# A change to a kernel

A Trainium2 kernel in raw Bass. Each change is traced through the code before it is run; then its result is given, and at the end why.

## The inputs

From the reference program:

~~~python
D_MODEL = 1024
BATCH = 1
SEQ = 256
DEPTH = 1
N_MEM = 256
GDN_HEADS = 4
GDN_DK = 128
GDN_DV = 128
GDN_CONV = 4
GDN_CHUNK = 64
DIFF_HEADS = 4
DIFF_DQK = 64
DIFF_DV = 2 * DIFF_DQK
Q_BLOCK = 128
XA_HEADS = 4
XA_DH = D_MODEL // XA_HEADS
N_EXPERTS = 32
TOP_K = 4
D_FF = D_MODEL
SWIGLU_ALPHA = 1.702
SWIGLU_LIMIT = 7.0
MOE_BLOCK = 128
LN_EPS = 1e-5
RMS_EPS = 1e-6
DEEPNORM_ALPHA = (2 * DEPTH) ** 0.25
DEEPNORM_BETA = (8 * DEPTH) ** -0.25
GDN_QK_W = GDN_HEADS * GDN_DK
GDN_V_W = GDN_HEADS * GDN_DV
DIFF_QK_W = DIFF_HEADS * 2 * DIFF_DQK
DIFF_V_W = DIFF_HEADS * DIFF_DV
MIX_WIDTH = GDN_V_W + DIFF_V_W
IN_SIZES = (GDN_QK_W, GDN_QK_W, GDN_V_W, GDN_V_W, GDN_HEADS, GDN_HEADS, DIFF_QK_W, DIFF_QK_W, DIFF_V_W)
IN_COLS = sum(IN_SIZES)
kernel_name = 'hybrid_gdn_diffattn_memxattn_moe_deepnorm'
~~~

The reference program's inputs, by name, type and shape:

~~~text
x: float32 [1, 256, 1024]
mem: float32 [1, 256, 1024]
w_in: float32 [1, 1024, 3592]
gdn_conv_w: float32 [1, 4, 1, 1536]
gdn_a_log: float32 [1, 4]
gdn_dt_bias: float32 [1, 4]
gdn_norm_w: float32 [1, 128]
diff_lq1: float32 [1, 64]
diff_lk1: float32 [1, 64]
diff_lq2: float32 [1, 64]
diff_lk2: float32 [1, 64]
diff_norm_w: float32 [1, 128]
w_out: float32 [1, 1024, 1024]
ln1_g: float32 [1, 1024]
ln1_b: float32 [1, 1024]
xa_wq: float32 [1, 1024, 1024]
xa_wk: float32 [1, 1024, 1024]
xa_wv: float32 [1, 1024, 1024]
xa_wo: float32 [1, 1024, 1024]
ln2_g: float32 [1, 1024]
ln2_b: float32 [1, 1024]
router_w: float32 [1, 1024, 32]
router_b: float32 [1, 32]
exp_w_gate: float32 [1, 32, 1024, 1024]
exp_b_gate: float32 [1, 32, 1024]
exp_w_up: float32 [1, 32, 1024, 1024]
exp_b_up: float32 [1, 32, 1024]
exp_w_down: float32 [1, 32, 1024, 1024]
exp_b_down: float32 [1, 32, 1024]
ln3_g: float32 [1, 1024]
ln3_b: float32 [1, 1024]
~~~

## The kernel

This version passes the check below. Parts that the changes do not touch are left out, as marked.

~~~python
from contextlib import ExitStack
import numpy as np
import concourse.bass as bass
from concourse import mybir
F32 = mybir.dt.float32
I32 = mybir.dt.int32
ALU = mybir.AluOpType
ACT = mybir.ActivationFunctionType
AX_X = mybir.AxisListType.X
P = 128
D_MODEL = 1024
SEQ = 256
TB = SEQ // P
# ... lines 14 to 26 left out
FIRST_LEVEL = 5
DIFF_D = 64
DIFF_SCALE = DIFF_D ** -0.5
LAMBDA_INIT = 0.8 - 0.6
XA_SCALE = 256 ** -0.5
NEG = -3.0e38
N_EXPERTS = 32
# ... lines 34 to 48 stand in the diff
    out = np.zeros((P, K_END), np.float32)
    out[:, K_ID:K_ID + P] = r == c
    out[:, K_UT:K_UT + P] = r <= c
    out[:, K_US:K_US + P] = r < c
    out[:, K_ONE:K_ONE + P] = 1.0
    future = np.where(c > r, NEG, 0.0)
# ... lines 55 to 60 stand in the diff
    eye[:] = np.arange(32)[None, None, :] == 8 * (r % 4)[:, :, None] + np.arange(8)[None, :, None]
    out[:, K_SOLVE + S_BLOCK:K_SOLVE + S_BLOCK + 4] = r // 32 == np.arange(4)[None, :]
    for level in range(FIRST_LEVEL, LEVELS):
        at = K_SOLVE + S_LEVT + P * (level - FIRST_LEVEL)
        out[:, at:at + P] = below(c, r, 1 << level)
# ... lines 66 to 70 left out
def unit_table():
# ... lines 72 to 78 left out
    for level in range(FIRST_LEVEL, LEVELS):
        u += [(f"M{level}_0", "A"), (f"M{level}_1", "A")]
        for g in range(TB):
            if level < LEVELS - 1:
                u += [(f"X{level}_{g}", "D")]
            u += [(f"XT{level}_{g}", "D")]
        u += LEVEL_FILL[level]
    u += [("U0", "A"), ("U1", "A"), ("WT", "A"), ("sc2_0", "D"), ("sc2_1", "D"), ("S", "A"), ("O0", "A"), ("aT1", "A")]
# ... lines 87 to 94 left out
    u += [("rt0", "D"), ("x2T3", "A"), ("rt1", "D"), ("acc0", "kept"), ("pos", "D"), ("acc1", "kept"), ("xg0", "A")]
# ... lines 96 to 98 left out
UNIT_AT = {name: i for i, (name, _) in enumerate(UNITS)}
N_UNITS = len(UNITS)
LAST_USE = {"xgT0": "pos", "cum": "rt1", "etab": "x2T3", "GT": "etab"}
def bank_at(name):
    while name in LAST_USE:
# ... lines 104 to 107 left out
def emptied(name):
    at = UNIT_AT[name]
    engine = UNITS[at][1]
    return engine, sum(e == engine for _, e in UNITS[:at + 1])
# ... lines 112 to 118 left out
N_ATT = len(ATTENTION_LOADS)
SLOTS = 6
G0, U0, G1, U1, D0, D1 = range(6)
ROLE_INPUT = ["exp_w_gate", "exp_w_up", "exp_w_gate", "exp_w_up", "exp_w_down", "exp_w_down"]
ROLE_FOLLOWS = [13, 14, 11, 12, 15, 16]
ROLE_RELEASES = [13, 13, 15, 15, 16, 17]
ROLE_SLOT = [i % SLOTS for i in ROLE_FOLLOWS]
SLOT_COLS = 4 * D_MODEL
ROLE_EARLIER = [sum(i % SLOTS == s for i in range(N_ATT)) for s in ROLE_SLOT]
def trunk_kernel(nc, d, out):
    ctx = ExitStack()
    with ctx:
        def sb(name, cols, dt=F32, rows=P):
            return ctx.enter_context(nc.sbuf_tensor(name, [rows, cols], dt))
        def sem(name):
            return ctx.enter_context(nc.semaphore(name))
        main_cols = [("ring", SLOTS * SLOT_COLS),
                     ("conv_out", CONV_CHUNKS * SEQ), ("sz", TB * 512),
                     ("memT_mem", KC * SEQ), ("mem_mem", TB * D_MODEL),
                     ("km", KC * SEQ), ("vm", TB * D_MODEL),
                     ("dqk", KC * SEQ), ("dv", TB * 512), ("lt_mem", 1024),
                     ("kv_mem", 2048), ("xT_mem", KC * SEQ),
                     ("ln_mem", 2 * D_MODEL), ("m1_mem", 1024), ("at_mem", 1024),
                     ("x_sb", TB * D_MODEL),
                     ("tail_mem", 1024),
                     ("conv_in", CONV_CHUNKS * (SEQ + PAD))]
        main = sb("main", sum(cols for _, cols in main_cols))
# ... lines 146 to 149 left out
        (ring, conv_out, sz, memT_mem, mem_mem, km, vm, dqk, dv, lt_mem, kv_mem, xT_mem, ln_mem, m1_mem, at_mem, x_sb,
         tail_mem, conv_in) = (region[n] for n, _ in main_cols)
        odd_slot = {G0: start["conv_out"], U0: start["dqk"], G1: start["memT_mem"], U1: start["km"],
                    D0: start["kv_mem"], D1: start["ln_mem"]}
# ... lines 154 to 161 stand in the diff
        mem3 = mem_mem[:, :].rearrange("p (b n) -> p b n", b=TB)
        memT = memT_mem[:, :].rearrange("p (k t) -> p k t", k=KC)
        cin = conv_in[:, :].rearrange("p (c t) -> p c t", c=CONV_CHUNKS)
        cout = conv_out[:, :].rearrange("p (c t) -> p c t", c=CONV_CHUNKS)
        qn, kn, vT = cout[:, 0:4, :], cout[:, 4:8, :], cout[:, 8:12, :]
        def pairs(mem, at, n=PAIRS):
            return mem[:, at:at + n * P].rearrange("p (g s) -> p g s", g=n)
        Dm, DT, L = pairs(conv_in, 0), pairs(conv_in, 1024), pairs(conv_in, 2048)
        X, XT, u_sb = Dm, DT, L
        wT, S_sb = pairs(conv_in, 0, 4), pairs(conv_in, 512, 4)
# ... lines 172 to 188 left out
        oT = conv_in[:, 0:2048].rearrange("p (k t) -> p k t", k=KC)
        ident = kst[:, K_ID:K_ID + P]
        upper = kst[:, K_UT:K_UT + P]
        strict = kst[:, K_US:K_US + P]
# ... lines 193 to 198 stand in the diff
        factor = conv_out[:, 0:1024].rearrange("p (r k) -> p r k", r=32)
        products = conv_out[:, 1024:1280]
        diag, diag_X, diag_XT = (conv_out[:, 256 * i:256 * (i + 1)].rearrange("p (g c) -> p g c", g=PAIRS) for i in (5, 6, 7))
        ln_g, ln_b = ln_mem[:, 0:D_MODEL], ln_mem[:, D_MODEL:2 * D_MODEL]
        ln3_at = ROLE_SLOT[G0] * SLOT_COLS
        ln3_g, ln3_b = ring[:, ln3_at:ln3_at + D_MODEL], ring[:, ln3_at + D_MODEL:ln3_at + 2 * D_MODEL]
        at = [0]
        def take(n):
            at[0] += n
            return small[:, at[0] - n:at[0]]
        columns = take(80)
        convw = columns[:, 0:48]
        gcol1, bcol1, gcol2, bcol2 = (columns[:, 48 + 8 * i:56 + 8 * i] for i in range(4))
        ba = take(16)
        beta = take(8)
        g_log = take(8)
        gcum = take(8)
        eg = take(8)
        begs = take(8)
        tails = take(8)
        sp_a, sp_b, sp_c = take(8), take(8), take(8)
        a_log, dt_b = take(4), take(4)
        lamv = take(4)
        neglam = take(1)
        rs16 = take(16)
        stat_mx, stat_nb, stat_l, stat_r = take(8), take(8), take(8), take(8)
        bn = take(12)
        mv = take(2)
        rstd = take(1)
        bn_fin = [bn, take(12)]
        mv_fin = [mv, take(2)]
        rstd_fin = [rstd, take(1)]
        shift_fin = take(1)
        offset = take(1)
# ... lines 233 to 243 stand in the diff
            return v.unsqueeze(1).broadcast_to([P, n, k])
        columns_raw = sz[0:80, 0:128]
# ... lines 246 to 258 stand in the diff
        biased_w3 = at_mem[:, 0:KC * N_EXPERTS].rearrange("p (k e) -> p k e", k=KC)
        router_sums = at_mem[:, 256:256 + 2 * N_EXPERTS]
        x2T = [mem.rearrange("p (k t) -> p k t", k=KC) for mem in (at_mem, m1_mem)]
        xgT = conv_in[:, 2304:2560].rearrange("p (v h u s) -> p v h u s", v=2, h=2, u=2)
        gselT = conv_in[:, 2560:2816]
        gpad = conv_in[:, 2816:3072].rearrange("p (b c e) -> p b c e", b=TB, c=2)
        gsel = conv_in[:, 2816:3072].rearrange("p (b c s) -> p b c s", b=TB, c=4)
        gsel_rows = conv_in[:, 2816:3072].rearrange("p (b s) -> p b s", b=TB)
        y_sb = tail_mem[:, 0:512]
        ebias = tail_mem[:, 512:1024].rearrange("p (w n) -> p w n", w=2)
        hT = kst[:, K_UT:K_UT + 256].rearrange("p (j f s) -> p j f s", j=4, f=2)
# ... lines 270 to 276 stand in the diff
        acc = [[bank(f"acc{2 * b + h}") for h in range(2)] for b in range(TB)]
        gu_bank, xgT_bank = bank("xg0"), bank("xgT0")
        guT_bank = y_bank = bank("etab")
        xg_bank = gselT_bank = bank("cum")
        unit_filled = sem("unit_filled")
        act_emptied = sem("act_emptied")
        dve_emptied = sem("dve_emptied")
        ring_full = [sem(f"ring_full{s}") for s in range(SLOTS)]
        odd_full = [sem(f"odd_full{role}") for role in range(6)]
# ... lines 286 to 289 left out
        ld_const, ld_lev, ld_mem, ld_vec, ld_ba = (sem(n) for n in ("ld_const", "ld_lev", "ld_mem", "ld_vec", "ld_ba"))
        ba_zero, ba_picked = sem("ba_zero"), sem("ba_picked")
        ba_parted, ba_copied = sem("ba_parted"), sem("ba_copied")
        ld_ln = sem("ld_ln")
        y_zero = sem("y_zero")
# ... lines 295 to 300 stand in the diff
        silu_ready = sem("silu_ready")
        sq_ready = sem("sq_ready")
        exp_ready = sem("exp_ready")
# ... lines 304 to 327 left out
        cnt_ready = sem("cnt_ready")
# ... lines 329 to 344 left out
        def wait_emptied(eng, name):
            engine, count = emptied(name)
            eng.wait_ge(act_emptied if engine == "A" else dve_emptied, count)
        block = ctx.enter_context(nc.Block())
        @block.sync
        def _(sp):
            for h in range(2):
                sp.dma_start(x3[:, 0, h * HALF:(h + 1) * HALF], d["x"][0, 0:P, h * HALF:(h + 1) * HALF]).then_inc(ld_x[h], 16)
            for k in range(4):
                sp.dma_start(slots[0][:, k, :], d["w_in"][0, k * P:(k + 1) * P, C_QK:C_QK + 1024])\
                    .then_inc(ring_full[0] if k == 3 else ld_first[k], 16)
            def load_needed_later():
                sp.dma_start(kst[:, K_ID + P:N_CONST], d["consts"][:, K_ID + P:N_CONST]).then_inc(ld_const, 16)
                for i, name in enumerate(["diff_lq1", "diff_lk1", "diff_lq2", "diff_lk2"]):
# ... lines 359 to 365 stand in the diff
                if i == 0:
                    continue
                if i == SLOTS:
                    load_needed_later()
                if i >= SLOTS:
                    sp.wait_ge(ring_used, i - SLOTS + 1)
                src = d[name][0, :, col:col + cols].rearrange("(k p) n -> p k n", p=P)
                if half is None:
                    dst = ring[:, (i % SLOTS) * 4096:(i % SLOTS + 1) * 4096].rearrange("p (k n) -> p k n", k=KC)
# ... lines 375 to 382 stand in the diff
                src = w[bass.ds(e, 1), h, :, :].rearrange("e p n -> p (e n)")
                sp.dma_start(dst, src).then_inc(odd_full[role] if odd else ring_full[ROLE_SLOT[role]], 16)
            def load_first(role):
                sp.wait_ge(ring_used, ROLE_RELEASES[role])
                load_role(role, 0, odd=False)
            sp.wait_ge(mix_ready, 4)
            load_role(G0, 1, odd=True)
            load_first(G0)
            load_first(U0)
            sp.wait_ge(unit_filled, UNIT_AT["xs3"] + 1)
            load_role(U0, 1, odd=True)
            load_first(G1)
            load_first(U1)
            sp.wait_ge(unit_filled, UNIT_AT["oT3"] + 1)
            load_role(G1, 1, odd=True)
            load_role(U1, 1, odd=True)
            load_role(D0, 1, odd=True)
            load_first(D0)
            load_first(D1)
# ... lines 402 to 421 stand in the diff
            sp.wait_ge(gu0_used, blocks_through(N_EXPERTS - 2))
            sp.dma_start(ln3_g, d["ln3_g"][0:1, :].partition_broadcast(P)).then_inc(ld_ln, 16)
            sp.dma_start(ln3_b, d["ln3_b"][0:1, :].partition_broadcast(P)).then_inc(ld_ln, 16)
            for h in range(2):
                cols = slice(h * HALF, (h + 1) * HALF)
                sp.wait_ge(fin_out, h + 1)
                sp.dma_start(out[0, 0:P, cols], x3[:, 0, cols]).then_inc(out_stored, 16)
            sp.wait_ge(out_stored, 64)
        @block.gpsimd
        def _(pool):
# ... lines 432 to 440 left out
            pool.affine_select(out=Dm, in_=Dm, pattern=[[0, PAIRS], [-1, P]], compare_op=ALU.is_gt, fill=0.0,
                               base=0, channel_multiplier=1).then_inc(dec_ready, 1)
            pool.wait_ge(dec_exp, 2)
            pool.affine_select(out=DT, in_=DT, pattern=[[0, PAIRS], [1, P]], compare_op=ALU.is_ge, fill=0.0,
# ... lines 445 to 455 left out
            pool.wait_ge(ld_lev, 16)
            for level in range(FIRST_LEVEL, LEVELS):
                if level == FIRST_LEVEL:
                    wait_emptied(pool, "vtok1")
                else:
                    pool.wait_ge(unit_filled, UNIT_AT[f"M{level - 1}_1"] + 1)
# ... lines 462 to 475 left out
            pool.tensor_tensor(x3[:, 1, :], x3[:, 1, :], ln_b, ALU.add).then_inc(ln_ready, 1)
# ... lines 477 to 482 left out
            pool.tensor_tensor(x3[:, 1, 0:HALF], x3[:, 1, 0:HALF], ln_b[:, 0:HALF], ALU.add).then_inc(ln_ready, 1)
            pool.sem_inc(y_copied, 1)
            pool.sem_inc(gselT_ready, 1)
            root(8, rstd_fin[0])
            root(9, rstd_fin[1])
            for h in range(2):
                cols = slice(h * HALF, (h + 1) * HALF)
                pool.wait_ge(fin_in, h + 1)
                pool.tensor_tensor(x3[:, 0, cols], x3[:, 0, cols], ln3_b[:, cols], ALU.add).then_inc(fin_out, 1)
        @block.scalar
        def _(act):
            act.dma_start(ident, d["consts"][:, K_ID:K_ID + P]).then_inc(ld_ident, 16)
            for h in range(2):
                act.dma_start(x3[:, 1, h * HALF:(h + 1) * HALF], d["x"][0, P:SEQ, h * HALF:(h + 1) * HALF]).then_inc(ld_x[2 + h], 16)
# ... lines 497 to 597 left out
            for level in range(FIRST_LEVEL, LEVELS):
                for g in range(TB):
                    empty(f"M{level}_{g}", M1[:, 4 * g:4 * g + 4, :], as3(4))
# ... lines 601 to 630 left out
            for w, n in enumerate(["exp_b_gate", "exp_b_up"]):
                act.dma_start(m1_mem[0:2 * N_EXPERTS, HALF * w:HALF * (w + 1)],
# ... lines 633 to 655 left out
            load_gains("ln2")
            cross_exp(3)
            act.wait_ge(y_zero, 1)
            for h in range(2):
# ... lines 660 to 665 stand in the diff
            empty_pT(1)
            empty_vm(3)
            empty_pT(2)
            empty_oT(0)
# ... lines 670 to 683 left out
            act.activation(expl, expl, ACT.Exp).then_inc(rt_exp, 1)
# ... lines 685 to 699 left out
            blocks = act.value_load(itab[0:1, T_CUM + N_EXPERTS - 1:T_CUM + N_EXPERTS], min_val=N_EXPERTS, max_val=MAX_BLOCKS)
# ... lines 701 to 707 left out
            for h in range(2):
                cols = slice(h * HALF, (h + 1) * HALF)
                act.wait_ge(out_ready, h + 1)
                act.dma_start(out[0, P:SEQ, cols], x3[:, 1, cols]).then_inc(out_stored, 16)
        @block.tensor
        def _(pe):
# ... lines 714 to 721 left out
            def arrived(i):
                pe.wait_ge(ring_full[i % SLOTS], 16 * (i // SLOTS + 1))
# ... lines 724 to 729 left out
            def channel_major(name, w, chunks, src):
                ps = begin(name)
                for j, c in enumerate(chunks):
                    for k in range(KC):
                        last = pe.matmul(ps[:, j * SEQ:(j + 1) * SEQ], w(k)[:, c * P:(c + 1) * P], src[:, k, :],
# ... lines 735 to 746 left out
            def used_up(n, after):
                pe.wait_ge(unit_filled, UNIT_AT[after] + 1)
                pe.sem_inc(ring_used, n)
# ... lines 750 to 757 left out
            for k in range(KC // 2):
# ... lines 759 to 762 left out
                for i in range(4):
                    ps = begin(f"qk{i}") if k == 0 else bank(f"qk{i}")
                    pe.matmul(ps[:, 0:SEQ], w(k)[:, 2 * i * P:(2 * i + 1) * P], xT[:, k, :], start=(k == 0), stop=False)
# ... lines 766 to 803 left out
            pe.matmul(ps[:, 0:PAIRS], upper, g_log, start=True, stop=True).then_inc(unit_filled, 1)
# ... lines 805 to 810 left out
            for i in range(4):
                pe.wait_ge(sq_ready, i + 1)
                ps = begin(f"ss{i}")
                pe.matmul(ps[:, :], ones, sq_mem[:, 512 * i:512 * (i + 1)], start=True, stop=True).then_inc(unit_filled, 1)
# ... lines 815 to 998 left out
            def cross_out(h):
# ... lines 1000 to 1003 left out
                for j in range(2):
                    for m in range(2):
                        c = 2 * h + j
                        last = pe.matmul(ps[:, j * SEQ:(j + 1) * SEQ], vm3[:, m, c * P:(c + 1) * P], pT[:, h, m, :],
# ... lines 1008 to 1020 left out
            pe.matmul(begin("rw")[:, 0:2 * N_EXPERTS], ones, router_sums, start=True, stop=True).then_inc(unit_filled, 1)
# ... lines 1022 to 1046 left out
            def route(ps, b, steps):
                for k in steps:
                    last = pe.matmul(ps[:, 0:N_EXPERTS], x2T[b][:, k, :], router_w3[:, k, :], start=(k == 0), stop=(k == KC - 1))
# ... lines 1050 to 1068 left out
            pe.wait_ge(chosen, 1)
            ps = begin("pos")
            pe.matmul(ps[:, 0:32], strict, M[:, 0:32], start=True, stop=True)
            pe.matmul(ps[:, 32:64], ones, M[:, 0:32], start=True, stop=False)
# ... lines 1073 to 1079 stand in the diff
                    quarters = x3[:, b, :].rearrange("p (h c u v) -> p h u c v", h=2, u=2, v=2)
                    for h in range(2):
                        for u in range(2):
                            at = 64 * h + CAP * u
                            last = pe.matmul(ps[at:at + CAP, 0:256], selw[:, b, :], quarters[:, h, u, :, :],
# ... lines 1085 to 1093 left out
            begin_sum(2)
            begin_sum(3)
            need("xg0")
            gathered_T(begin("xgT0")).then_inc(unit_filled, 1)
# ... lines 1098 to 1105 stand in the diff
                for b in range(TB):
                    last = pe.transpose(ps[:, b * P:(b + 1) * P], gpad[:, b, :, :].rearrange("p c e -> p (c e)"), ident)
                last.then_inc(unit_filled, 1)
# ... lines 1109 to 1115 stand in the diff
                for h in range(2):
                    last = pe.matmul(acc[b][h][:, :], gselT[64 * h:64 * h + 64, b * P:(b + 1) * P],
# ... lines 1118 to 1129 stand in the diff
                def gate_up(k):
                    for side, role in ((0, (G0, G1)[k // 4]), (1, (U0, U1)[k // 4])):
                        for f in range(2):
                            at = 64 * side + CAP * f
                            last = pe.matmul(gu_bank[at:at + CAP, :], xg_chunk(k), weights(role, k, f),
                                             start=(k == 0), stop=(k == KC - 1))
                    return last
                arrived(G0)
# ... lines 1138 to 1144 stand in the diff
                    block_table()
                arrived(G1)
                arrived(U1)
                for k in range(4, KC):
                    last = gate_up(k)
                last.then_inc(gu_done, 1)
                if first:
                    gates_T()
                    need("cum", "etab", "GT")
                    pe.sem_inc(gselT_done, 1)
# ... lines 1155 to 1167 left out
                def down(f, role):
                    arrived(role)
                    for pair in range(2):
                        for h in range(2):
                            for odd_j in range(2):
                                at, j = 64 * h + CAP * odd_j, 2 * pair + odd_j
                                last = pe.matmul(y_bank[at:at + CAP, :], hT[:, j, f, :], weights(role, j, h),
# ... lines 1175 to 1177 left out
                down(0, D0).then_inc(d0_used, 1)
# ... lines 1179 to 1182 left out
                down(1, D1).then_inc(y_done, 1)
            need("xgT0")
            work(0, 0, odd=False, first=True)
# ... lines 1186 to 1198 stand in the diff
                scatter(b, final=True)
        @block.vector
        def _(dve):
            tt, ts, stt = dve.tensor_tensor, dve.tensor_scalar, dve.scalar_tensor_tensor
# ... lines 1203 to 1208 left out
            dve.reduce_sum(ba_pick, ident.rearrange("p (c n) -> p n c", c=4)[:, 0:8, :], AX_X).then_inc(ba_picked, 1)
            for i in (0, 2, 1, 3):
                dve.tensor_copy(xT[:, 4 * (i % 2):4 * (i % 2) + 4, (i // 2) * P:(i // 2 + 1) * P], as3(filled(f"xT{i}"), 4)).then_inc(dve_emptied, 1)
            dve.wait_ge(ba_parted, 1)
            dve.tensor_copy(ba_parts, bank("ba")[:, 0:SEQ]).then_inc(ba_copied, 1)
            ps = filled("ba")
            dve.tensor_copy(ba, ps[:, SEQ:SEQ + 16]).then_inc(dve_emptied, 1)
            dve.tensor_copy(columns, filled("columns")[:, 0:80]).then_inc(dve_emptied, 1)
# ... lines 1217 to 1222 left out
            tt(s3[2], ba3[:, :, 4:8], dt3, ALU.add)
            dve.drain()
            stt(sp_b, sp_c, -1.0, sp_c, ALU.mult, ALU.max).then_inc(gate_step, 1)
            ts(sp_c, sp_c, 0.0, None, ALU.max)
            dve.drain()
            dve.wait_ge(exp_ready, 4)
            ts(beta, sp_a, 1.0, None, ALU.add)
            tt(sp_c, sp_c, sp_b, ALU.add)
# ... lines 1231 to 1234 left out
            ts(g_log, sp_c, -1.0, None, ALU.mult)
# ... lines 1236 to 1238 left out
            dve.sem_inc(gate_step, 1)
            names = {0: "qk0", 1: "qk1", 2: "qk2", 3: "qk3", 4: "v0", 5: "v1"}
            dve.wait_ge(pad_zero, 1)
            for j in range(6):
                wait_emptied(dve, names[j])
                for tap in range(GDN_TAPS):
                    for c in (2 * j, 2 * j + 1):
                        w = convw[:, 12 * tap + c:12 * tap + c + 1]
                        if tap == 0:
                            last = ts(cout[:, c, :], cin[:, c, 0:SEQ], w, None, ALU.mult)
                        else:
                            last = stt(cout[:, c, :], cin[:, c, tap:tap + SEQ], w, cout[:, c, :], ALU.mult, ALU.add)
# ... lines 1251 to 1258 left out
            for i in range(2):
                dve.reduce_sum(lamv[:, i:i + 1], lam_raw[:, 128 * i:128 * i + 64], AX_X)
            dve.drain()
            dve.sem_inc(lam_in, 1)
            ts(dnw_keep[:, :], dnw, 1.0 - LAMBDA_INIT, None, ALU.mult)
            dve.tensor_copy(gcum, filled("gcum")[:, 0:PAIRS]).then_inc(dve_emptied, 1)
            dve.drain()
            dve.sem_inc(gate_step, 1)
            for g in range(TB):
# ... lines 1268 to 1272 left out
                tt(diff[:, 4 * g:4 * g + 4, :], ps, row_b(gcum[:, 4 * g:4 * g + 4], 4, P), ALU.subtract).then_inc(dve_emptied, 1)
            dve.drain()
            dve.sem_inc(dec_in, 1)
            ts(Dm, diff, 0.0, None, ALU.max).then_inc(dec_in, 1)
            ts(DT, diff, 0.0, None, ALU.min).then_inc(dec_in, 1)
# ... lines 1278 to 1280 left out
            for i in range(4):
                dve.wait_ge(l2_exp, i + 1)
                part = conv_out[:, 512 * i:512 * (i + 1)]
                stt(part, part, GDN_DK ** -0.5 if i < 2 else 1.0, sq_mem[:, 512 * i:512 * (i + 1)],
# ... lines 1285 to 1287 left out
            tt(qd, qd, qn[:, :, P:SEQ], ALU.mult)
            dve.wait_ge(exp_ready, 6)
            tt(begs, beta, eg, ALU.mult)
            for g in range(TB):
                tt(vbeta[:, 4 * g:4 * g + 4, :], as3(filled(f"vtok{g}"), 4), row_b(beta[:, 4 * g:4 * g + 4], 4, P),
                   ALU.mult).then_inc(dve_emptied, 1)
            dve.wait_ge(dec_ready, 1)
            for g in range(TB):
# ... lines 1296 to 1300 left out
                dve.sem_inc(dve_emptied, 1)
                dve.sem_inc(lmat_ready, 1)
            dve.wait_ge(dec_ready, 2)
            for g in range(TB):
                tt(AT[:, 4 * g:4 * g + 4, :], as3(filled(f"KQ{g}"), 4), DT[:, 4 * g:4 * g + 4, :], ALU.mult).then_inc(dve_emptied, 1)
            ps = as3(filled("ktok0"), 4)
            tt(ktail, ps, row_b(tails[:, 0:4], 4, P), ALU.mult)
            tt(kbg[:, 0:4, :], ps, row_b(begs[:, 0:4], 4, P), ALU.mult).then_inc(dve_emptied, 1)
            tt(kbg[:, 4:8, :], as3(filled("ktok1"), 4), row_b(begs[:, 4:8], 4, P), ALU.mult).then_inc(dve_emptied, 1)
            dve.wait_ge(ld_lev, 16)
# ... lines 1311 to 1334 left out
            def shifted(h, c):
# ... lines 1336 to 1340 left out
                tt(p, ps[:, 0:384], causal, ALU.add).then_inc(dve_emptied, 1)
# ... lines 1342 to 1345 left out
                ts(stat_nb[:, s:s + 2], stat_mx[:, s:s + 2], -DIFF_SCALE, None, ALU.mult).then_inc(sm_in, 1)
# ... lines 1347 to 1359 left out
            for level in range(FIRST_LEVEL, LEVELS):
                for g in range(TB):
                    gs = slice(4 * g, 4 * g + 4)
                    if level < LEVELS - 1:
                        ps = as3(filled(f"X{level}_{g}"), 4)
                        tt(X[:, gs, :], X[:, gs, :], ps, ALU.subtract).then_inc(dve_emptied, 1)
                    ps = as3(filled(f"XT{level}_{g}"), 4)
                    tt(XT[:, gs, :], XT[:, gs, :], ps, ALU.subtract).then_inc(dve_emptied, 1)
# ... lines 1368 to 1373 left out
            def mean_square(i):
                part = rs16[:, 4 * i:4 * i + 4]
                ts(part, part, 1.0 / P, RMS_EPS, ALU.mult, ALU.add).then_inc(var_in, 1)
# ... lines 1377 to 1389 left out
            wait_emptied(dve, "U1")
            tt(vnew, u_sb[:, 4:8, :], ps, ALU.subtract).then_inc(vnew_ready, 1)
            dve.drain()
            dve.sem_inc(dve_emptied, 1)
# ... lines 1394 to 1410 left out
            def standardise(b):
# ... lines 1412 to 1415 left out
                ts(rstd, mv[:, 1:2], LN_EPS, None, ALU.add).then_inc(var_in, 1)
                roots[0] += 1
                dve.wait_ge(var_out, roots[0])
                return ts(xb, xb, mv[:, 0:1], rstd, ALU.subtract, ALU.mult)
            def residual(name, b, h, stats=bn3):
                part = x3[:, b, h * HALF:(h + 1) * HALF]
                stt(part, part, ALPHA, filled(name)[:, :], ALU.mult, ALU.add).then_inc(dve_emptied, 1)
                dve.drain()
                dve.bn_stats(stats[:, h, :], part)
            def empty_T(name, gains):
                ps = filled(name)
                for j in range(4):
                    k = 4 + j
                    last = ts(xT[:, k, P:2 * P], ps[:, j * P:(j + 1) * P], gains[0][:, k:k + 1], gains[1][:, k:k + 1],
                              ALU.mult, ALU.add)
                last.then_inc(dve_emptied, 1)
            for b in range(TB):
                dve.tensor_copy(xT[:, 4:8, b * P:(b + 1) * P], as3(filled(f"mixT{2 * b + 1}"), 4)).then_inc(dve_emptied, 1)
            for b in range(TB):
# ... lines 1435 to 1437 left out
                if b == 0:
# ... lines 1439 to 1443 left out
                    tt(x3[:, 0, :], x3[:, 0, :], ln_b, ALU.add).then_inc(ln_ready, 1)
            empty_T("x1T3", (gcol1, bcol1))
            def cross_probs(h):
                dve.wait_ge(xsm_exp, 2 * h + 2)
                dve.sem_inc(dve_emptied, 1)
# ... lines 1449 to 1451 left out
            for h in range(HEADS):
# ... lines 1453 to 1455 left out
                dve.reduce_max(stat_mx[:, 2 * h:2 * h + 2], ps, AX_X)
                dve.drain()
                ts(stat_nb[:, 2 * h:2 * h + 2], stat_mx[:, 2 * h:2 * h + 2], -XA_SCALE, None, ALU.mult).then_inc(xsm_in, 1)
            cross_probs(HEADS - 1)
            dve.wait_ge(ln_ready, 2)
            ts(alpha_eye, ident, ALPHA, None, ALU.mult).then_inc(alpha_ready, 1)
            dve.wait_ge(ld_rt, 32)
            tt(biased_w3, router_w3, row_b(bcol2, KC, N_EXPERTS), ALU.mult)
            dve.drain()
            tt(router_w3, router_w3, row_b(gcol2, KC, N_EXPERTS), ALU.mult)
            dve.drain()
            dve.reduce_sum(router_sums[:, 0:N_EXPERTS], router_w3.rearrange("p k e -> p e k"), AX_X)
            dve.reduce_sum(router_sums[:, N_EXPERTS:2 * N_EXPERTS], biased_w3.rearrange("p k e -> p e k"), AX_X)
            dve.drain()
            dve.sem_inc(rsum_ready, 1)
            ps = filled("rw")
            stt(router_w3, ps[:, 0:N_EXPERTS].unsqueeze(1).broadcast_to([P, KC, N_EXPERTS]), -1.0 / D_MODEL, router_w3, ALU.mult, ALU.add)
            tt(rb, rb, ps[:, N_EXPERTS:2 * N_EXPERTS], ALU.add)
            dve.drain()
            dve.sem_inc(dve_emptied, 1)
            bn_pair = [v.rearrange("p (a s) -> p a s", a=2) for v in bn_fin]
            l3, e3, M3, G3 = (v.rearrange("p (b n) -> p b n", b=2) for v in (logit, expl, M, G))
            def spread_of(b):
# ... lines 1479 to 1481 left out
                ts(rstd_fin[b], mv_fin[b][:, 1:2], LN_EPS, None, ALU.add).then_inc(var_in, 1)
            def choose(b):
                top = top8[:, 8 * b:8 * b + 8]
                stt(l3[:, b, :], filled(f"rt{b}")[:, 0:N_EXPERTS], rstd_fin[b], rb, ALU.mult, ALU.add).then_inc(dve_emptied, 1)
                if b == 1:
                    stt(offset, mv_fin[1][:, 0:1], -1.0, rstd_fin[1], ALU.mult, ALU.mult).then_inc(offset_in, 1)
# ... lines 1488 to 1494 left out
                ts(M3[:, b, :], M3[:, b, :], NEG, None, ALU.is_equal).then_inc(chosen, 1)
# ... lines 1496 to 1502 left out
            stt(x3[:, 0, :], x3[:, 0, :], mv_fin[0][:, 0:1], ln_g, ALU.subtract, ALU.mult)
            dve.drain()
            stt(x3[:, 0, :], x3[:, 0, :], rstd_fin[0], ln_b, ALU.mult, ALU.add).then_inc(ln_ready, 1)
# ... lines 1506 to 1510 left out
            for b in range(TB):
                ts(e3[:, b, :], l3[:, b, :], top8[:, 8 * b:8 * b + 1], None, ALU.subtract)
            dve.drain()
            dve.sem_inc(rt_in, 1)
            upper_half = slice(HALF, D_MODEL)
            dve.wait_ge(scaled_x, 2)
            tt(x3[:, 1, upper_half], x3[:, 1, upper_half], ln_g[:, upper_half], ALU.mult)
# ... lines 1518 to 1527 stand in the diff
                    last = ts(selw[:, b, :], iota[:, 0:CAP], pos2[:, b, bass.ds(e, 1)], M2[:, b, bass.ds(e, 1)], ALU.is_equal, ALU.mult)
                last.then_inc(sel_ready, 1)
                dve.drain()
# ... lines 1531 to 1552 stand in the diff
            tt(G, expl, M, ALU.mult)
            dve.drain()
            dve.tensor_reduce(gsum, G3, AX_X, ALU.add)
            dve.drain()
# ... lines 1557 to 1559 left out
            tt(gpad[:, :, :, 0:N_EXPERTS], G3.unsqueeze(2).broadcast_to([P, TB, 2, N_EXPERTS]),
               gsum.unsqueeze(2).unsqueeze(3).broadcast_to([P, TB, 2, N_EXPERTS]), ALU.mult).then_inc(route_ready, 1)
# ... lines 1562 to 1568 left out
            blocks = dve.value_load(itab[0:1, T_CUM + N_EXPERTS - 1:T_CUM + N_EXPERTS], min_val=N_EXPERTS, max_val=MAX_BLOCKS)
            def block_vectors(n, e):
                e_next = dve.value_load(itab[0:1, bass.ds(n + (T_E + 1), 1)], min_val=0, max_val=N_EXPERTS - 1)
                dve.drain()
                dve.wait_ge(gselT_done, n + 1)
                for b in range(TB):
                    last = ts(gsel[:, b, :, :], tile_b(selw[:, b, :], 4, CAP), G2[:, b, bass.ds(e, 1)], None, ALU.mult)
# ... lines 1576 to 1580 left out
                def biased(dst, w):
                    b = bias4[w][:, bass.ds(e, 1), :, :].rearrange("p e f j -> p j (e f)")
                    return tt(dst, gT[:, :, w, :, :], b.unsqueeze(3).broadcast_to([P, 4, 2, CAP]), ALU.add)
# ... lines 1584 to 1586 left out
                ts(mg, mg, SWIGLU_LIMIT, None, ALU.min).then_inc(mg_ready, 1)
                biased(mu, 1)
                dve.drain()
                ts(mu, mu, SWIGLU_LIMIT, -SWIGLU_LIMIT, ALU.min, ALU.max)
                dve.drain()
                stt(mu, mu, 1.0, mg, ALU.add, ALU.mult)
# ... lines 1593 to 1598 left out
            with dve.Fori(1, blocks) as n:
                e = dve.value_load(itab[0:1, bass.ds(n + T_E, 1)], min_val=0, max_val=N_EXPERTS - 1)
# ... lines 1601 to 1606 left out
            def variance(b):
# ... lines 1608 to 1610 left out
                ts(rstd_fin[b], mv_fin[b][:, 1:2], LN_EPS, None, ALU.add).then_inc(var_in, 1)
            def gained(h):
                x, g, _ = halves(0, h)
                dve.wait_ge(standardised, h + 1)
                tt(x, x, g, ALU.mult).then_inc(fin_in, 1)
            def centred(h):
                x, g, _ = halves(1, h)
                stt(x, acc[1][h][:, :], mv_fin[1][:, 0:1], g, ALU.subtract, ALU.mult)
# ... lines 1619 to 1624 left out
            stt(shift_fin, mv_fin[0][:, 0:1], -1.0, rstd_fin[0], ALU.mult, ALU.mult).then_inc(shift_ready, 1)
# ... lines 1626 to 1633 left out
            for h in range(2):
                x, _, shift = halves(1, h)
                stt(x, x, rstd_fin[1], shift, ALU.mult, ALU.add).then_inc(out_ready, 1)
# ... lines 1637 to 1640 left out
def kernel(**inputs):
# ... lines 1642 to 1647 left out
    for name in _INS:
        a = _np.ascontiguousarray(inputs[name])
        arrays[f"in_{name}_dram"] = a
        args[name] = nc.dram_tensor(f"in_{name}_dram", a.shape, _mybir.dt.from_np(a.dtype), kind="ExternalInput").ap()
    a = constants()
    arrays["in_consts_dram"] = a
    args["consts"] = nc.dram_tensor("in_consts_dram", a.shape, _mybir.dt.from_np(a.dtype), kind="ExternalInput").ap()
# ... lines 1655 to 1658 left out
~~~

## The check

Each version is built for the chip and then run in the instruction-level simulator with its race detector on. The run must end, and the outputs must be finite and agree with the reference within bounds. A version can fail by a data race, a semaphore race, a deadlock, NaN or inf, wrong values, a read of memory that it has not written, or a refusal by the build. The simulator fills memory that was never written with NaN and refuses most reads of bytes that still belong to an earlier tile.

## Change 1, to the kernel above

~~~diff
--- before.py
+++ after.py
@@ -34,15 +34,29 @@
 TOP_K = 4
 CAP = 32
 TABLE = 64
+FIRST_EXPERTS = 2
 MAX_BLOCKS = N_EXPERTS + SEQ * TOP_K // CAP
 SWIGLU_ALPHA = 1.702
 SWIGLU_LIMIT = 7.0
 C_QK, C_VZ, C_BA, C_DQK, C_DV, IN_COLS = 0, 1024, 2048, 2056, 3080, 3592
 K_ID, K_IOTA, K_UT, K_US, K_ONE, K_CM, K_SOLVE = 0, 128, 192, 320, 448, 576, 960
+R_KEY, R_AT, R_KEYCOL, R_E, R_MINUS_E = 0, 32, 65, 66, 67
 N_CONST = K_SOLVE
 S_EYE, S_BLOCK, S_LEVT = 0, 256, 260
 N_SOLVE = S_LEVT + P * (LEVELS - FIRST_LEVEL)
-K_END = K_SOLVE + N_SOLVE
+K_RANK = K_SOLVE + N_SOLVE
+N_RANK = 68
+K_END = K_RANK + N_RANK
+def rank_at_position():
+    heavy, light = list(range(FIRST_EXPERTS, 16)), list(range(16, N_EXPERTS))
+    last = light.pop()
+    order = list(range(FIRST_EXPERTS))
+    while heavy or light:
+        if light:
+            order.append(light.pop())
+        if heavy:
+            order.append(heavy.pop(0))
+    return np.array(order + [last])
 def constants():
     r = np.arange(P)[:, None]
     c = np.arange(P)[None, :]
@@ -55,6 +69,14 @@
     out[:, K_CM:K_CM + P] = future
     out[:, K_CM + 2 * P:K_CM + 3 * P] = future
     out[:, K_IOTA:K_IOTA + TABLE] = np.arange(TABLE)
+    e = np.arange(N_EXPERTS)
+    tie = np.where(e < FIRST_EXPERTS, 1e6 * (FIRST_EXPERTS - e), 0.0) - e
+    out[:, K_RANK + R_KEY:K_RANK + R_KEY + N_EXPERTS] = tie
+    out[0:N_EXPERTS, K_RANK + R_KEYCOL] = tie
+    out[0:N_EXPERTS, K_RANK + R_E] = e
+    out[0:N_EXPERTS, K_RANK + R_MINUS_E] = -e
+    out[:, K_RANK + R_AT:K_RANK + R_AT + N_EXPERTS] = rank_at_position()
+    out[:, K_RANK + R_AT + N_EXPERTS] = -1.0
     def below(t, s, size):
         return (t // (2 * size) == s // (2 * size)) & (t % (2 * size) >= size) & (s % (2 * size) < size)
     eye = out[:, K_SOLVE + S_EYE:K_SOLVE + S_EYE + 256].reshape(P, 8, 32)
@@ -154,8 +176,8 @@
         def weights_at(role, odd):
             return odd_slot[role] if odd else ROLE_SLOT[role] * SLOT_COLS
         kst = sb("kst", N_CONST)
-        small = sb("small", 700)
-        itab = sb("itab", TABLE + 32, I32)
+        small = sb("small", 704)
+        itab = sb("itab", 2 * TABLE + 2 * N_EXPERTS, I32)
         slots = [ring[:, s * 4096:(s + 1) * 4096].rearrange("p (k n) -> p k n", k=4) for s in range(SLOTS)]
         x3 = x_sb[:, :].rearrange("p (b n) -> p b n", b=TB)
         xT = xT_mem[:, :].rearrange("p (k t) -> p k t", k=KC)
@@ -193,6 +215,9 @@
         ones = kst[:, K_ONE:K_ONE + P]
         causal = kst[:, K_CM:K_CM + 3 * P]
         iota = kst[:, K_IOTA:K_IOTA + TABLE]
+        ranks = kst[0:N_EXPERTS, K_CM + 2 * P:K_CM + 2 * P + N_RANK]
+        key_row, rank_at = ranks[:, R_KEY:R_KEY + N_EXPERTS], ranks[:, R_AT:R_AT + N_EXPERTS + 1]
+        key_col, expert_id, minus_id = (ranks[:, c:c + 1] for c in (R_KEYCOL, R_E, R_MINUS_E))
         levT = {level: ln_mem[:, S_LEVT + P * i:S_LEVT + P * (i + 1)] for i, level in enumerate(range(FIRST_LEVEL, LEVELS))}
         block_mask = ln_mem[:, S_BLOCK:S_BLOCK + 4]
         solved = ln_mem[:, S_EYE:S_EYE + 256].rearrange("p (j r) -> p j r", j=8)
@@ -233,11 +258,14 @@
         top8 = take(16)
         gsum = take(2)
         nblk, cumc = take(2), take(2)
+        filling, own_key, rank, position = (take(1)[0:N_EXPERTS, :] for _ in range(4))
         rb = take(32)
         eps_rms = take(1)
         minus_half = take(4)
-        logit, expl, M, G, pos = (take(64) for _ in range(5))
-        assert at[0] <= 700
+        dnw_keep = take(128)
+        logit, expl = dnw_keep[:, 0:64], dnw_keep[:, 64:128]
+        M, G, pos = (take(64) for _ in range(3))
+        assert at[0] <= 704
         def row_b(v, n, k):
             return v.unsqueeze(2).broadcast_to([P, n, k])
         def tile_b(v, n, k):
@@ -246,13 +274,15 @@
         lam_raw = vm[:, 0:256]
         gnw = vm[:, 256:384]
         dnw = km[:, 0:128]
-        dnw_keep = sb("dnw_keep", 128)
         w_ba = dqk[:, 0:256].rearrange("p (k n) -> p k n", k=KC)
         ba_parts = dqk[:, 256:512]
         ba_pick = dqk[:, 512:520]
         xg_sb, gu_sb = conv_in[:, 0:256], conv_in[:, 512:1024]
         emask = conv_in[0:N_EXPERTS, 512:576]
-        erow = conv_in[0:1, 576:640]
+        erow = conv_in[0:1, 576:576 + 2 * TABLE]
+        keys, at_rank, through_position, at_position = (
+            conv_in[0:N_EXPERTS, at:at + n] for at, n in ((704, 32), (736, 32), (768, 32), (800, 33)))
+        block_steps = conv_in[0:N_EXPERTS, 840:840 + SEQ // CAP - 1]
         mg, mu = (conv_in[:, 256 * i:256 * (i + 1)].rearrange("p (j f s) -> p j f s", j=4, f=2) for i in (4, 5))
         router_w = conv_in[:, 2048:2048 + KC * N_EXPERTS]
         router_w3 = router_w.rearrange("p (k e) -> p k e", k=KC)
@@ -270,7 +300,7 @@
         selw = kst[:, K_CM + P:K_CM + P + TB * CAP].rearrange("p (b s) -> p b s", b=TB)
         alpha_eye = kst[:, K_CM:K_CM + P]
         bias_raw = m1_mem[0:2 * N_EXPERTS, :].rearrange("p (w c j) -> p w j c", w=2, j=4)
-        T_E, T_CUM = 0, TABLE
+        T_P, T_E, T_CUM, T_ORDER = 0, TABLE, 2 * TABLE, 2 * TABLE + N_EXPERTS
         banks = [ctx.enter_context(nc.psum_tensor(f"bank{i}", [P, 512], F32)) for i in range(8)]
         def bank(name):
             return banks[bank_at(name)]
@@ -295,6 +325,7 @@
         alpha_ready = sem("alpha_ready")
         ld_rt, ld_bias, ld_bdown = sem("ld_rt"), sem("ld_bias"), sem("ld_bdown")
         ld_cols = sem("ld_cols")
+        ld_rank = sem("ld_rank")
         gu0_used = sem("gu0_used")
         pad_zero = sem("pad_zero")
         conv_ready = sem("conv_ready")
@@ -359,7 +390,7 @@
                     sp.dma_start(lam_raw[:, 64 * i:64 * i + 64], d[name][0:1, :].partition_broadcast(P)).then_inc(ld_vec, 16)
                 for dst, name in ((gnw, "gdn_norm_w"), (dnw, "diff_norm_w")):
                     sp.dma_start(dst, d[name][0:1, :].partition_broadcast(P)).then_inc(ld_vec, 16)
-                sp.dma_start(ln_mem[:, 0:N_SOLVE], d["consts"][:, K_SOLVE:K_END]).then_inc(ld_lev, 16)
+                sp.dma_start(ln_mem[:, 0:N_SOLVE], d["consts"][:, K_SOLVE:K_RANK]).then_inc(ld_lev, 16)
                 sp.dma_start(mem3, d["mem"][0].rearrange("(b p) n -> p b n", p=P)).then_inc(ld_mem, 16)
                 sp.dma_start(rb, d["router_b"][0:1, :].partition_broadcast(P)).then_inc(ld_rt, 16)
             for i, (name, col, cols, half) in enumerate(ATTENTION_LOADS):
@@ -375,8 +406,8 @@
                 else:
                     dst, src = slots[i % SLOTS], src[:, 4 * half:4 * half + 4, :]
                 sp.dma_start(dst, src).then_inc(ring_full[i % SLOTS], 16)
-            def load_role(role, e, odd, ahead=0):
-                w = d[ROLE_INPUT[role]][0, ahead:].rearrange("e (h p j) n -> e h p (j n)", h=2, j=4)
+            def load_role(role, e, odd):
+                w = d[ROLE_INPUT[role]][0].rearrange("e (h p j) n -> e h p (j n)", h=2, j=4)
                 h = (0, 0, 1, 1, 0, 1)[role]
                 at = weights_at(role, odd)
                 dst = main[:, at:at + SLOT_COLS]
@@ -402,20 +433,21 @@
             sp.wait_ge(ln_ready, 5)
             load_role(D1, 1, odd=True)
             sp.wait_ge(tab_ready, 1)
-            def blocks_through(e, ahead=0):
-                return sp.value_load(itab[0:1, bass.ds(e + (T_CUM + ahead), 1)], min_val=1, max_val=MAX_BLOCKS)
-            def load_expert(e, ahead, odd):
-                done = blocks_through(e, ahead - 2)
+            def blocks_through(p, ahead=0):
+                return sp.value_load(itab[0:1, bass.ds(p + (T_CUM + ahead), 1)], min_val=1, max_val=MAX_BLOCKS)
+            def load_expert(p, ahead, odd):
+                done = blocks_through(p, ahead - 2)
+                e = sp.value_load(itab[0:1, bass.ds(p + (T_ORDER + ahead), 1)], min_val=0, max_val=N_EXPERTS - 1)
                 sp.wait_ge(gu0_used, done)
-                load_role(G0, e, odd, ahead)
-                load_role(U0, e, odd, ahead)
+                load_role(G0, e, odd)
+                load_role(U0, e, odd)
                 sp.wait_ge(gu_done, done)
-                load_role(G1, e, odd, ahead)
-                load_role(U1, e, odd, ahead)
+                load_role(G1, e, odd)
+                load_role(U1, e, odd)
                 sp.wait_ge(d0_used, done)
-                load_role(D0, e, odd, ahead)
+                load_role(D0, e, odd)
                 sp.wait_ge(y_done, done)
-                load_role(D1, e, odd, ahead)
+                load_role(D1, e, odd)
             with sp.Fori(0, N_EXPERTS // 2 - 1) as pair:
                 load_expert(pair * 2, 2, odd=False)
                 load_expert(pair * 2, 3, odd=True)
@@ -660,6 +692,7 @@
                 act.dma_start(y_sb[64 * h:64 * h + N_EXPERTS, :], d["exp_b_down"][0][:, h * HALF:(h + 1) * HALF]).then_inc(ld_bdown, 16)
             act.dma_start(router_w.rearrange("p (k e) -> p k e", k=KC),
                           d["router_w"][0].rearrange("(k p) e -> p k e", p=P)).then_inc(ld_rt, 16)
+            act.dma_start(ranks, d["consts"][0:N_EXPERTS, K_RANK:K_END]).then_inc(ld_rank, 16)
             empty_vm(2)
             empty("bT", ebias, as3(2))
             empty_pT(0)
@@ -1073,7 +1106,9 @@
             pe.wait_ge(chosen, 2)
             pe.matmul(ps[:, 32:64], strict, M[:, 32:64], start=False, stop=True)
             pe.matmul(ps[0:32, 64:65], M[:, 0:32], ones[:, 0:1], start=True, stop=False)
-            pe.matmul(ps[0:32, 64:65], M[:, 32:64], ones[:, 0:1], start=False, stop=True).then_inc(unit_filled, 1)
+            pe.matmul(ps[0:32, 64:65], M[:, 32:64], ones[:, 0:1], start=False, stop=True)
+            pe.matmul(ps[0:32, 96:128], ones[:, 0:32], M[:, 0:32], start=True, stop=False)
+            pe.matmul(ps[0:32, 96:128], ones[:, 0:32], M[:, 32:64], start=False, stop=True).then_inc(unit_filled, 1)
             begin_sum(1)
             def gather(ps):
                 for b in range(TB):
@@ -1098,8 +1133,12 @@
             def block_counts():
                 pe.wait_ge(cnt_ready, 1)
                 ps = begin("cum")
-                pe.matmul(ps[0:32, 0:1], upper[0:32, 0:32], nblk[0:32, 0:1], start=True, stop=True)
-                pe.matmul(ps[0:1, 32:64], nblk[0:32, 0:1], upper[0:32, 0:32], start=True, stop=True).then_inc(unit_filled, 1)
+                pe.wait_ge(ld_rank, 16)
+                pe.matmul(ps[0:32, 0:1], through_position, nblk[0:32, 0:1], start=True, stop=True)
+                pe.matmul(ps[0:32, 1:2], at_position[:, 1:33], expert_id, start=True, stop=False)
+                pe.matmul(ps[0:32, 1:2], at_position[:, 0:32], minus_id, start=False, stop=True)
+                pe.matmul(ps[0:1, 32:64], nblk[0:32, 0:1], through_position, start=True, stop=True)
+                pe.matmul(ps[0:1, 64:96], expert_id, at_position[:, 0:32], start=True, stop=True).then_inc(unit_filled, 1)
             def gates_T():
                 pe.wait_ge(route_ready, 1)
                 ps = begin("GT")
@@ -1109,7 +1148,8 @@
             def block_table():
                 pe.wait_ge(cnt_ready, 2)
                 ps = begin("etab")
-                pe.matmul(ps[0:1, 0:64], ones[0:32, 0:1], emask, start=True, stop=True).then_inc(unit_filled, 1)
+                pe.matmul(ps[0:1, 0:TABLE], ones[0:32, 0:1], emask, start=True, stop=True)
+                pe.matmul(ps[0:1, TABLE:2 * TABLE], cumc[0:32, 1:2], emask, start=True, stop=True).then_inc(unit_filled, 1)
             def xg_chunk(k):
                 return xgT[:, k % 2, k // 4, k % 4 // 2, :]
             def scatter(b, final=False):
@@ -1118,12 +1158,12 @@
                                      y_sb[64 * h:64 * h + 64, :], start=False, stop=final)
                     if final:
                         last.then_inc(scat_done, 1)
-            def work(n, e, odd, first=False):
+            def work(n, p, odd, first=False):
                 def arrived(role):
                     if odd:
-                        pe.wait_ge(odd_full[role], e * 8 + 8)
+                        pe.wait_ge(odd_full[role], p * 8 + 8)
                     else:
-                        pe.wait_ge(ring_full[ROLE_SLOT[role]], e * 8 + 16 * (ROLE_EARLIER[role] + 1))
+                        pe.wait_ge(ring_full[ROLE_SLOT[role]], p * 8 + 16 * (ROLE_EARLIER[role] + 1))
                 def weights(role, k, half):
                     at = weights_at(role, odd) + (k % 4) * D_MODEL + half * HALF
                     return main[:, at:at + HALF]
@@ -1138,7 +1178,7 @@
                 arrived(U0)
                 for k in range(4):
                     last = gate_up(k)
-                    if first and k == 0:
+                    if first and k == 1:
                         block_counts()
                 last.then_inc(gu0_used, 1)
                 if first:
@@ -1186,13 +1226,13 @@
             pe.wait_ge(tab_ready, 1)
             blocks = pe.value_load(itab[0:1, T_CUM + N_EXPERTS - 1:T_CUM + N_EXPERTS], min_val=N_EXPERTS, max_val=MAX_BLOCKS)
             with pe.Fori(1, blocks) as n:
-                e = pe.value_load(itab[0:1, bass.ds(n + T_E, 1)], min_val=0, max_val=N_EXPERTS - 1)
-                parity = pe.to_reg(e % 2)
+                p = pe.value_load(itab[0:1, bass.ds(n + T_P, 1)], min_val=0, max_val=N_EXPERTS - 1)
+                parity = pe.to_reg(p % 2)
                 pe.wait_ge(xgT_ready, n)
                 with pe.If_eq(parity, 0):
-                    work(n, e, odd=False)
+                    work(n, p, odd=False)
                 with pe.If_ne(parity, 0):
-                    work(n, e, odd=True)
+                    work(n, p, odd=True)
             pe.wait_ge(y_copied, blocks + 1)
             pe.wait_ge(gselT_ready, blocks + 1)
             for b in range(TB):
@@ -1518,10 +1558,9 @@
             dve.drain()
             tt(x3[:, 1, upper_half], x3[:, 1, upper_half], ln_b[:, upper_half], ALU.add).then_inc(ln_ready, 1)
             ps = filled("pos")
+            counts_ps = ps
             dve.tensor_copy(pos, ps[:, 0:64])
-            dve.tensor_copy(cumc[0:32, 0:1], ps[0:32, 64:65])
-            dve.drain()
-            dve.sem_inc(dve_emptied, 1)
+            dve.drain()
             M2, pos2, G2 = M3, pos.rearrange("p (b n) -> p b n", b=2), G3
             def select(e):
                 for b in range(TB):
@@ -1531,22 +1570,37 @@
                 for b in range(TB):
                     ts(pos2[:, b, bass.ds(e, 1)], pos2[:, b, bass.ds(e, 1)], float(CAP), None, ALU.subtract)
             select(0)
-            ts(nblk[0:32, 0:1], cumc[0:32, 0:1], float(CAP), 1.0, ALU.is_gt, ALU.add)
-            for r in range(2, SEQ // CAP):
-                dve.drain()
-                stt(nblk[0:32, 0:1], cumc[0:32, 0:1], float(r * CAP), nblk[0:32, 0:1], ALU.is_gt, ALU.add)
+            dve.wait_ge(ld_rank, 16)
+            stt(keys, counts_ps[0:32, 96:128], 64.0, key_row, ALU.mult, ALU.add)
+            stt(own_key, counts_ps[0:32, 64:65], 64.0, key_col, ALU.mult, ALU.add)
+            ts(filling, counts_ps[0:32, 64:65], 1.0 / CAP, None, ALU.mult)
+            dve.drain()
+            dve.sem_inc(dve_emptied, 1)
+            ts(keys, keys, own_key, None, ALU.is_gt)
+            ts(block_steps, iota[0:32, 1:SEQ // CAP], filling, None, ALU.is_lt)
+            dve.drain()
+            dve.reduce_sum(rank, keys, AX_X)
+            dve.reduce_sum(nblk[0:32, 0:1], block_steps, AX_X)
+            dve.drain()
+            stt(at_rank, rank_at[:, 0:32], rank, iota[0:32, 0:32], ALU.is_equal, ALU.mult)
+            ts(at_position, rank_at, rank, None, ALU.is_equal)
+            ts(nblk[0:32, 0:1], nblk[0:32, 0:1], 1.0, None, ALU.add)
+            dve.drain()
+            dve.reduce_sum(position, at_rank, AX_X)
+            dve.drain()
+            ts(through_position, iota[0:32, 0:32], position, None, ALU.is_ge)
             dve.drain()
             dve.sem_inc(cnt_ready, 1)
             ps = filled("cum")
-            dve.tensor_copy(cumc[0:32, 1:2], ps[0:32, 0:1])
-            dve.tensor_copy(itab[0:1, T_CUM:T_CUM + 32], ps[0:1, 32:64])
+            dve.tensor_copy(cumc[0:32, :], ps[0:32, 0:2])
+            dve.tensor_copy(itab[0:1, T_CUM:T_CUM + 2 * N_EXPERTS], ps[0:1, 32:96])
             dve.drain()
             dve.sem_inc(dve_emptied, 1)
-            ts(emask, iota[0:32, :], cumc[0:32, 1:2], None, ALU.is_ge).then_inc(cnt_ready, 1)
+            ts(emask, iota[0:32, :], cumc[0:32, 0:1], None, ALU.is_ge).then_inc(cnt_ready, 1)
             ps = filled("etab")
-            ts(erow, ps[0:1, 0:64], float(N_EXPERTS - 1), None, ALU.min).then_inc(dve_emptied, 1)
-            dve.drain()
-            dve.tensor_copy(itab[0:1, T_E:T_E + 64], erow)
+            ts(erow, ps[0:1, 0:2 * TABLE], float(N_EXPERTS - 1), None, ALU.min).then_inc(dve_emptied, 1)
+            dve.drain()
+            dve.tensor_copy(itab[0:1, T_P:T_P + 2 * TABLE], erow)
             dve.drain()
             dve.sem_inc(tab_ready, 1)
             dve.wait_ge(rt_exp, 1)
~~~

### Trace

1. The hunks in order.
 - Constants: `FIRST_EXPERTS`, `R_*`, `K_RANK`, `N_RANK = 68`, `rank_at_position()`, and new columns in `constants()`.
 - `small` goes from 700 to 704, `itab` from 96 to 192 int32.
 - `ranks` is a view on `kst[0:32, 832:900]`.
 - `small` gains four `[32,1]` scalars; `dnw_keep` moves into it, with `logit, expl` laid over it.
 - `erow` widens to 128; `keys`, `at_rank`, `through_position`, `at_position`, `block_steps` sit in `conv_in` 704:847.
 - `T_P, T_E, T_CUM, T_ORDER = 0, 64, 128, 160`; semaphore `ld_rank`.
 - The `ld_lev` load ends at `K_RANK`; `load_role` drops `ahead`; `load_expert` goes by position.
 - The Scalar queue gains a DMA into `ranks`.
 - PE: a count group in bank "pos", five matmuls in "cum", two in "etab", `block_counts` at `k == 1`, and `p` for `e` in `work`.
 - DVE: the ranking code.

2. Constants. `heavy` is 2..15 (14), `light` is 16..31 less `last = 31` (15). The order is [0, 1, 30, 2, 29, 3, ...], 2 + 14 + 15 + 1 = 32 entries, each rank once. The row columns are 0:32 keys, 32:64 ranks, 64 = -1, then 65, 66, 67: 68 in all. `K_SOLVE:K_RANK` is `N_SOLVE` wide, so the level load keeps its shape.

3. `small`. The `take` calls through `offset` add to 261; `top8` 277, `gsum` 279, `nblk, cumc` 283, four scalars 287, `rb` 319, `eps_rms` 320, `minus_half` 324, `dnw_keep` 452, `M, G, pos` 644. That is under 704. SBUF columns change by +4 + 96 - 128, a fall.

4. Is `dnw_keep` still needed when `logit` is written? `choose` writes `l3` after `filled("rt{b}")`, the router product of x2. The diff norm that uses `dnw_keep` feeds the attention mix, the residual and then x2. Its reading lines are left out, but by dataflow they precede the router. Nothing printed reads it late.

5. `ranks` in `kst`. The bytes 832:900 are the third block of `causal`, read by `tt(p, ps[:, 0:384], causal, ALU.add)`. `alpha_eye` is 576:704, `selw` 704:768, `hT` 192:448, so none overlap. Can the DMA overtake the last causal read? It is issued after `cross_exp(3)`, which consumes cross-attention statistics; DVE makes those after the softmax loop, with drains before `xsm_in`. The wait inside `cross_exp` is left out, but its input is `stat_nb` of head 3. Both consumers have `wait_ge(ld_rank, 16)`: DVE before `keys`, PE in `block_counts`. One DMA increments it by 16, the full count that the Trainium skill's DMA page asks for. No line between that DMA and its issue waits on either consumer.

6. Bank "pos". Could the extra `start=True` spoil an open group? The `[:, 32:64]` group ends with `stop=True`, then `[0:32, 64:65]` opens and closes, then `[0:32, 96:128]` opens and closes. The Trainium skill's PSUM page says that a start clears bits over bank × quadrant, not data; no group is open at a start. `unit_filled` moves to the last matmul, so `filled("pos")` covers both counts. `ones[:, 0:32]` as stationary gives 32 output rows, each holding all 32 counts.

7. Late release of "pos". `dve.sem_inc(dve_emptied, 1)` now follows `select(0)` and three PSUM reads, after a drain. PE needs it at `begin("xgT0")` (`LAST_USE["xgT0"] = "pos"`). Before that PE gathers with `selw`, whose `sel_ready` comes from `select(0)`. DVE in between waits only for `ld_rank`. No cycle; the increment remains before "cum" in DVE order.

8. Keys. Expert 0 has 2e6 + 64c, expert 1 has 1e6 - 1 + 64c, the rest 64c - e with c ≤ 256. All are below 2^24 and distinct, so `is_gt` against `own_key` gives ranks 0..31, with experts 0 and 1 at ranks 0 and 1. Each dependent DVE pair has a drain: `keys`/`own_key`/`filling` before the compares, those before the sums, `rank` before `at_rank`, `position` before `through_position`, and a drain before `cnt_ready`. The `stt` calls take at most one PSUM input each, which is legal.

9. Blocks. `block_steps` is r < count/32 for r = 1..7, plus 1. Count 32 gives 1, count 33 gives 2, count 256 gives 8: the same as the removed loop.

10. "cum". `through_position[e,q] = q >= position[e]`, so column 0 is the blocks through position q. Column 1 is order[q+1] - order[q]; for q = 31 the -1 column matches nothing and the result is -order[31]. Row 32:64 is the cumulative row and 64:96 the order row, copied to `itab[128:192]`, exactly its end. The accumulating pair in column 1 is adjacent, with no start between. All operands start at partition 0 with K = 32.

11. "etab". `emask[q,n] = n >= cum[q]`. The first row counts finished positions, so it gives p. The second sums differences to order[p] - order[0], and order[0] = 0 by step 8. Past the end it gives 0, and p is clamped to 31. `erow` has 128 columns and fills `itab[0:128]`. `cumc` is drained before the `emask` instruction that raises `cnt_ready` to 2.

12. Does scratch in `conv_in` collide? `erow` is 576:704, then 704, 736, 768, 800:833, 840:847: disjoint. `gu_sb` covers 512:1024. For the first block the small tables are read by PE before `last.then_inc(gu_done, 1)`, and DVE finished its reads before `cnt_ready`. `erow` is later than `gu_done` may be, but it already lay in `gu_sb`; the line that writes `gu_sb` is left out. The earlier `oT`, `X` and `S` contents feed x2 and hence the router, so they are dead. Lines 172 to 188, which may name other views, are left out.

13. `gate_up` interrupted at `k == 1`: `gu_bank` is "xg0", while "cum" shares "rt1"'s bank. The open group is in another bank, so starts in "cum" do not clear it. k runs 0..3 there, so the call occurs once, before `block_table`.

14. Weights. Trip 0: position 2, even, waits for cum[0], expert order[2]; position 3, odd, waits for cum[1]. Middle trip pair 7: positions 16 and 17. Last, pair 14: positions 30 and 31, `itab` index 191. PE waits for `p * 8 + 8` when odd (p = 1: 16, p = 3: 32) and `p * 8 + 16 * (...)` when even, matching one load per position per parity. Positions 0 and 1 use the preloaded experts 0 and 1, which step 8 guarantees. `ln3_g` still waits for position 30.

15. DVE's block loop reads `n + T_E`, the expert, for `select`, gates and biases; PE reads `n + T_P`. `e_next` at n = 63 would read `itab[128]`, the first cumulative count, at most 8: inside the table and range. SP reads `itab` only after `tab_ready`.

16. No fault emerges. The riskiest new access is the DMA into the `causal` bytes, closed by its place after `cross_exp(3)` together with the two `wait_ge(ld_rank, 16)` lines. Remaining doubt lies in unprinted views of `conv_in` and `kst`. The forecast is a pass.

Verdict before the run: it passes the check (chance of passing: 86 in 100).

### Result

The version passed the check. It also gave the right result on a Trainium2 chip.

## Why change 1 passed

A near version was refused by the build:

~~~text
AssertionError: ran out of SBUF while allocating tensor itab (dt.int32[128, 192]); need 768B, have 672B (base=228672, top=229344)
  line 1703, in kernel: trunk_kernel(nc, args, out)
  line 178, in trunk_kernel: itab = sb("itab", 2 * TABLE + 2 * N_EXPERTS, I32)
  line 152, in sb: return ctx.enter_context(nc.sbuf_tensor(name, [rows, cols], dt))
~~~

From that version to this one (the hunks that bear on the fault; 3 others are left out):

~~~diff
--- before.py
+++ after.py
@@ -40,10 +40,12 @@
 SWIGLU_LIMIT = 7.0
 C_QK, C_VZ, C_BA, C_DQK, C_DV, IN_COLS = 0, 1024, 2048, 2056, 3080, 3592
-K_ID, K_IOTA, K_UT, K_US, K_ONE, K_CM, K_RANK, K_SOLVE = 0, 128, 192, 320, 448, 576, 960, 1028
+K_ID, K_IOTA, K_UT, K_US, K_ONE, K_CM, K_SOLVE = 0, 128, 192, 320, 448, 576, 960
 R_KEY, R_AT, R_KEYCOL, R_E, R_MINUS_E = 0, 32, 65, 66, 67
 N_CONST = K_SOLVE
 S_EYE, S_BLOCK, S_LEVT = 0, 256, 260
 N_SOLVE = S_LEVT + P * (LEVELS - FIRST_LEVEL)
-K_END = K_SOLVE + N_SOLVE
+K_RANK = K_SOLVE + N_SOLVE
+N_RANK = 68
+K_END = K_RANK + N_RANK
 def rank_at_position():
     heavy, light = list(range(FIRST_EXPERTS, 16)), list(range(16, N_EXPERTS))
@@ -214,5 +216,5 @@
         causal = kst[:, K_CM:K_CM + 3 * P]
         iota = kst[:, K_IOTA:K_IOTA + TABLE]
-        ranks = kst[0:N_EXPERTS, K_RANK:K_RANK + R_MINUS_E + 1]
+        ranks = kst[0:N_EXPERTS, K_CM + 2 * P:K_CM + 2 * P + N_RANK]
         key_row, rank_at = ranks[:, R_KEY:R_KEY + N_EXPERTS], ranks[:, R_AT:R_AT + N_EXPERTS + 1]
         key_col, expert_id, minus_id = (ranks[:, c:c + 1] for c in (R_KEYCOL, R_E, R_MINUS_E))
@@ -261,5 +263,7 @@
         eps_rms = take(1)
         minus_half = take(4)
-        logit, expl, M, G, pos = (take(64) for _ in range(5))
+        dnw_keep = take(128)
+        logit, expl = dnw_keep[:, 0:64], dnw_keep[:, 64:128]
+        M, G, pos = (take(64) for _ in range(3))
         assert at[0] <= 704
         def row_b(v, n, k):
@@ -271,5 +275,4 @@
         gnw = vm[:, 256:384]
         dnw = km[:, 0:128]
-        dnw_keep = sb("dnw_keep", 128)
         w_ba = dqk[:, 0:256].rearrange("p (k n) -> p k n", k=KC)
         ba_parts = dqk[:, 256:512]
@@ -689,4 +693,5 @@
             act.dma_start(router_w.rearrange("p (k e) -> p k e", k=KC),
                           d["router_w"][0].rearrange("(k p) e -> p k e", p=P)).then_inc(ld_rt, 16)
+            act.dma_start(ranks, d["consts"][0:N_EXPERTS, K_RANK:K_END]).then_inc(ld_rank, 16)
             empty_vm(2)
             empty("bT", ebias, as3(2))
@@ -1129,4 +1134,5 @@
                 pe.wait_ge(cnt_ready, 1)
                 ps = begin("cum")
+                pe.wait_ge(ld_rank, 16)
                 pe.matmul(ps[0:32, 0:1], through_position, nblk[0:32, 0:1], start=True, stop=True)
                 pe.matmul(ps[0:32, 1:2], at_position[:, 1:33], expert_id, start=True, stop=False)
@@ -1565,4 +1571,5 @@
                     ts(pos2[:, b, bass.ds(e, 1)], pos2[:, b, bass.ds(e, 1)], float(CAP), None, ALU.subtract)
             select(0)
+            dve.wait_ge(ld_rank, 16)
             stt(keys, counts_ps[0:32, 96:128], 64.0, key_row, ALU.mult, ALU.add)
             stt(own_key, counts_ps[0:32, 64:65], 64.0, key_col, ALU.mult, ALU.add)
~~~

The tightest place is SBUF. The near version's message says `itab` needs 768 B with 672 B left (229344 - 228672), 96 B short. There `K_SOLVE` was 1028, so `kst` with `N_CONST = K_SOLVE` held the 68 rank columns permanently: 272 B more. `small` is allocated before `itab` and ends at column 644 of 704 in both versions. With `kst` back at 960 columns, at least 944 B remain before `itab` and at least 176 B after it. The separate `dnw_keep = sb("dnw_keep", 128)` comes later and needs 512 B, so it would not fit either (not run alone). Laying `logit, expl` over `dnw_keep = take(128)` inside `small` removes that request.

The rule is the allocator's limit, stated by the message. The saving costs two reuses of memory: `ranks` overwrites the third block of `causal`, and `logit` overwrites the norm weights. The first is kept right by placing `act.dma_start(ranks, ...)` after `cross_exp(3)` and by both `wait_ge(ld_rank, 16)`. The second holds because `choose` writes `logit` only after the router product, which depends on the diff norm. The run passed in the simulator and on the chip.

The trace in hindsight. Step 3 decided the build: +4 + 96 - 128 is -28 columns, or 112 B less than the passing kernel, so no space total was needed; its sum of 644 columns recounts. Steps 4 and 5 closed the two reuses that pay for the space, and step 16 rightly named the DMA into `causal`. Steps 4, 5, 12 and 13 leaned partly on left-out lines: the reads of `dnw_keep`, the wait inside `cross_exp`, the writer of `gu_sb`, and the bank map. The pass settles these for the simulator, and the right result on the chip agrees for that run.

To carry over. When a change adds constants or tables to a nearly full SBUF, add up the allocations in order in bytes, then check that each region reused to make room has had its last read before the new write.
